# A change to a kernel

A Trainium2 kernel in raw Bass. Each change is traced through the code before it is run; then its result is given, and at the end why.

## The inputs

From the reference program:

~~~python
D_MODEL = 1024
BATCH = 1
SEQ = 256
DEPTH = 1
GRID_W = 64
N_META = 16
EPS = 1e-6
NA_HEADS = 8
NA_HEAD_DIM = 64
NA_WIDTH = NA_HEADS * NA_HEAD_DIM
NA_WIN_H = 8
NA_WIN_W = 16
HG_HEADS = 4
HG_DK = 128
HG_DV = 128
HG_KDIM = HG_HEADS * HG_DK
HG_VDIM = HG_HEADS * HG_DV
HG_CHUNK = 16
D_FF = 4 * D_MODEL
IN_SPLIT = (NA_WIDTH, NA_WIDTH, NA_WIDTH,
            HG_KDIM, HG_KDIM, HG_KDIM, HG_VDIM, HG_VDIM,
            D_MODEL, D_MODEL)
IN_COLS = sum(IN_SPLIT)
DEPTH_2 = 2
CHUNK = 64
POOL_WINDOWS = (2, 4, 8, 16)
POOL_GROUP = D_MODEL // 4
POOL_WIDTH = 4 * POOL_GROUP
SGU_LEN = 128
SGU_HEAD_DIM = 128
SGU_WIDTH = D_MODEL
SGU_HEADS = SGU_WIDTH // SGU_HEAD_DIM
GLA_HEADS = 4
GLA_KW = D_MODEL // 2
GLA_VW = D_MODEL
GLA_DK = GLA_KW // GLA_HEADS
GLA_DV = GLA_VW // GLA_HEADS
GLA_RANK = 16
GLA_TAU = 16.0
SB_HEAD_DIM = 128
SB_WIDTH = D_MODEL
SB_HEADS = SB_WIDTH // SB_HEAD_DIM
SB_QBLOCK = 128
EVEN_IN = sum(EVEN_SIZES)
ODD_IN = sum(ODD_SIZES)
N_ODD = DEPTH_2 // 2
def setup_inputs(seed=0):
    out = dict(first_inputs(seed))
    for name, value in second_inputs(seed + 1).items():
        if name != "x":
            out[name + "_2"] = value
    return out
def setup_inputs(seed=0):
    import zlib
    import numpy as np
    out = dict(_drawn_inputs(seed))
    spreads = {}
    factors = {'hg_norm': 3.026,
     'na_rpb': 6.484,
     'hg_lb_logits': 3.232,
     'pool_scale_2': 4.539,
     'sgu_norm_g_2': 8.0,
     'sgu_b_2': 3.517,
     'gla_gate_b_2': 7.006,
     'gla_norm_g_2': 8.0}
    for name, (base, spread) in spreads.items():
        noise = np.random.default_rng([zlib.crc32(name.encode()), seed]).standard_normal(out[name].shape)
        drawn = base * np.exp(spread * noise) if base else spread * noise
        out[name] = __import__('jax').numpy.asarray(drawn.astype(out[name].dtype))
    for name, factor in factors.items():
        out[name] = (out[name] * factor).astype(out[name].dtype)
    return out
~~~

## The kernel

This version passes the check below. Parts that the changes do not touch are left out, as marked.

~~~python
from contextlib import ExitStack
import numpy as np
import concourse.bass as bass
from concourse import mybir
F32 = mybir.dt.float32
F32R = mybir.dt.float32r
U8 = mybir.dt.uint8
ALU = mybir.AluOpType
ACT = mybir.ActivationFunctionType
AX = mybir.AxisListType
EPS = 1e-6
NRAW = 6
# ... lines 13 to 28 left out
def in_order(cols, parts, two):
    todo = [(i, q) for i in range(cols) for q in range(parts)]
    return sorted(todo, key=lambda iq: (iq[0] // 2, iq[1], iq[0]) if iq[0] < 2 else (iq[0], 0, 0)) if two else todo
BY_TURNS = ("o", "up0", "a", "qk")
def plan():
    out = []
    def mat(name, c0, c1, k0=0, nk=8, w=256, two=False):
        n = 1024 // w
        for i, q in in_order((c1 - c0) // w, nk // n, two):
# ... lines 38 to 46 left out
    mat("w_na_out", 0, 1024, nk=4)
    mat("w_in", 5632, 6144)
    mat("w_hg_out", 0, 1024, nk=4)
# ... lines 50 to 102 left out
SHARE = {n: k for k, names in SHARED.items() for n in names}
class Counts:
    def __init__(self, sem):
        self.sem, self.sems, self.n, self.last, self.value, self.by = sem, {}, {}, {}, {}, {}
# ... lines 107 to 114 left out
    def up(self, name, *events):
        key = SHARE.get(name, name)
        assert self.by.setdefault(key, self.owner) == self.owner, name
        self.n[key] = self.last[name] = self.n.get(key, 0) + 1
        for ev in events:
            assert not self.known or self.value[name, ev] == self.n[key], (name, ev)
            self.value[name, ev] = self.n[key]
        return self.of(name), 1
    def at(self, name, event):
        return self.of(name), self.value[name, event] if self.known else self.value.get((name, event), 1)
    def now(self, name):
        return self.of(name), self.last[name]
    def second(self):
        self.n, self.last, self.known = {}, {}, True
# ... lines 129 to 137 left out
    def wait_ge(self, sem, value):
        if self.reached.get(sem.name, 0) < value:
            self.reached[sem.name] = value
            self.real.wait_ge(sem, value)
# ... lines 142 to 161 left out
    def scalar_tensor_tensor(self, *a, **k):
        return self.real.scalar_tensor_tensor(*a, **k)
# ... lines 164 to 173 left out
class Walk:
# ... lines 175 to 190 left out
    def tiles(self, label, name, c0, c1, start, unit, leave, k0=0, nk=8, width=256, t0=0):
        nb, kn = width // 128, 8 if width == 128 else 4
        for n, q in in_order((c1 - c0) // width, nk // kn, label in BY_TURNS):
# ... lines 194 to 196 left out
            j = self.unit_of[name, k0 + kn * q, c0 + width * n]
            self.feed(j)
            unit(j, kn * q, kn, tiles)
            self.between()
            self.step()
            if kn * (q + 1) == nk:
                leave(tiles)
                self.left |= {(label, t) for t in tiles}
    def rows(self, label, name, c0, c1, start, unit, leave):
        width = min(512, c1 - c0)
        kn = 1024 // width
        for col in range(c0, c1, width):
            start(col - c0)
            for q in range(0, 8, kn):
                j = self.unit_of[name, q, col]
                self.feed(j)
                unit(j, q, kn, width, col - c0)
                self.between()
                if q + kn < 8:
# ... lines 216 to 241 left out
def build(nc, ws, par, cst, msk, xt, xk, biasd, negwd, late, bsd, wtd, crd, out):
# ... lines 243 to 246 left out
    with ExitStack() as ctx:
# ... lines 248 to 252 left out
        up, at, now = c.up, c.at, c.now
# ... lines 254 to 342 left out
        XA = (XAh[:, :, 16:272], XAl[:, :, 16:272])
# ... lines 344 to 396 left out
        def bk(*key):
            return banks[bank_of[key]] if c.known or key in bank_of else banks[0]
        AT_ONCE = ("mlp", "even", "fin", "odd")
        ALONE = ("k", "oo2", "zf", "a", "qk", "glr")
        def tile(label, t, n=256):
            if label in ALONE:
                return bk(label, t)[:, 0:n]
            return bk(label.rstrip("0123") if label[:4] == "down" else label, t // 2)[
                :, 256 * (t % 2):256 * (t % 2) + 256]
# ... lines 406 to 437 left out
        def last_unit(name, k0, c):
            return "unit", unit_of[name, k0, c]
# ... lines 440 to 446 left out
        def halves(a, b):
# ... lines 448 to 467 left out
        def sync_program(e):
            c.start("sp")
            e.dma_start(P[:, :], par).then_inc(one["par"], 16)
            for n in range(3):
                e.dma_start(hK[:, 2 * n:2 * n + 2, :], xk[:, 2 * n:2 * n + 2, :]).then_inc(x_sem[n], 16)
# ... lines 473 to 475 left out
            for i in range(1, len(items)):
                if i == 2:
                    e.dma_start(hK[:, 6:8, :], xk[:, 6:8, :]).then_inc(x_sem[3], 16)
# ... lines 479 to 498 left out
        def tensor_program(e):
# ... lines 500 to 505 left out
            class Banks:
                def __init__(self, base):
                    self.base, self.freed, self.i = base, [()] * 4, 0
                def take(self, *key):
                    while self.freed[self.i % 4] is None:
                        self.i += 1
                    n = self.i % 4
                    self.i += 1
                    for event in self.freed[n]:
                        e.wait_ge(*at(*event))
                    self.freed[n] = None
                    bank_of[key] = self.base + n
                    return banks[self.base + n]
                def give(self, key, *events):
                    self.freed[bank_of[key] - self.base] = events
            main, side = Banks(0), Banks(4)
            def three(dst, a, b, first, last, low_first):
                for n, (i, j) in enumerate([(1, 0), (0, 0), (0, 1)] if low_first else [(0, 1), (0, 0), (1, 0)]):
                    m = e.matmul(dst, a[i], b[j], start=first and n == 0, stop=last and n == 2)
                return m
            def three_wide(dst, a, b, first, last):
                width = dst.shape[1]
                for n, (i, j) in enumerate([(0, 1), (0, 0), (1, 0)]):
                    for c in range(0, width, 256):
                        m = e.matmul(dst[:, c:c + 256], a[i], b[j][:, c:c + 256], start=first and n == 0 and c == 0,
                                     stop=last and n == 2 and c + 256 == width)
                return m
            def two_wide(dst, a, b, first, last):
                width = dst.shape[1]
                for n in range(2):
                    for c in range(0, width, 256):
                        m = e.matmul(dst[:, c:c + 256], a, b[n][:, c:c + 256], start=first and n == 0 and c == 0,
                                     stop=last and n == 1 and c + 256 == width)
                return m
            def t_tiles(label, name, c0, c1, X, ready, freed, k0=0, nk=8, n0=0, n1=256, width=256, xk=0, t0=0,
                        ring_of=lambda t: main):
                if label not in ALONE:
                    t_pairs(label, name, c0, c1, X, ready, freed, main, k0, t0, None, nk, n0, xk)
                    return
# ... lines 545 to 550 stand in the diff
                    else:
                        e.wait_ge(*low_at(j))
# ... lines 553 to 559 stand in the diff
                        for event in ready(xk + q + k):
                            e.wait_ge(*at(*event))
                        s = slice(128 * b, 128 * b + 128)
                        last = q + k == nk - 1
                        m = three(bk(label, t)[:, 0:n1 - n0], (hi[:, k, s], lo[:, k, s]),
                                  (X[0][:, xk + q + k, n0:n1], X[1][:, xk + q + k, n0:n1]),
                                  q + k == 0, last, True)
# ... lines 567 to 572 stand in the diff
                w.tiles(label, name, c0, c1, start, unit, leave, k0, nk, width, t0)
            def first(label, name, X, site):
                t_tiles(label, name, 0, 1024, X, unnormed(site), lambda t: [(label + "_scaled", t)], n1=258,
                        ring_of=lambda t: side if t in (4, 5) else main)
            def t_pairs(label, name, c0, c1, X, ready, freed, ring, k0=0, t0=0, group=None, nk=8, n0=0, xk=0):
                base = label if group is None else label[:-1]
                opens, ends = group in (None, 0), group in (None, 3)
                of, cols = (in_halves, both_halves) if X is XU else (lambda x: x, lambda x: x[:, n0:n0 + 256])
                def start(tiles):
                    if opens:
                        ring.take(base, tiles[0] // 2)
                def unit(j, q, kn, tiles):
                    e.wait_ge(*low_at(j))
                    hi, lo = (x.rearrange("p (k n) -> p k n", n=256) for x in half(j))
                    for k in range(4):
                        for event in ready(xk + q + k):
                            e.wait_ge(*at(*event))
                        for b, t in enumerate(tiles):
                            s = slice(128 * b, 128 * b + 128)
                            m = three(of(tile(label, t)), (hi[:, k, s], lo[:, k, s]),
                                      (cols(X[0][:, xk + q + k, :]), cols(X[1][:, xk + q + k, :])),
                                      opens and q + k == 0 and b == 0, ends and q + k == nk - 1 and b == 1, True)
                    m.then_inc(*up("mm", *[("unit", j)] + [(label, t) for t in tiles] * (q + 4 == nk)))
                def leave(tiles):
                    if ends:
                        ring.give((base, tiles[0] // 2), *[event for t in tiles for event in freed(t)])
                w.tiles(label, name, c0, c1, start, unit, leave, k0, nk, t0=t0)
            def t_rows(label, name, c0, c1, X, ready, freed, tokens):
                def start(col):
                    for b in range(len(tokens)):
                        main.take(label, col, b)
                def unit(j, q, kn, width, col):
                    e.wait_ge(*low_at(j))
                    hi, lo = (x.rearrange("p (k n) -> p k n", n=width) for x in half(j))
                    for b, (t0, t1) in enumerate(tokens):
                        for k in range(kn):
                            for event in ready(q + k):
                                e.wait_ge(*at(*event))
                            last = q + k == 7
                            if t0 == META2:
                                e.wait_ge(*at("meta2", 0))
                                m = two_wide(bk(label, col, b)[0:t1 - t0, 0:width], XAh[:, q + k, t0:t1],
                                             (lo[:, k, :], hi[:, k, :]), q + k == 0, last)
                            else:
                                m = three_wide(bk(label, col, b)[0:t1 - t0, 0:width],
                                               (X[0][:, q + k, t0:t1], X[1][:, q + k, t0:t1]),
                                               (hi[:, k, :], lo[:, k, :]), q + k == 0, last)
                            ends = [(label, col, b)] * last + [("unit", j)] * (k == kn - 1 and b == len(tokens) - 1)
                            if ends:
                                m.then_inc(*up("mm", *ends))
# ... lines 623 to 625 left out
                w.rows(label, name, c0, c1, start, unit, leave)
            def square_sum(site, k, *freed):
                if k == 5 or site in AT_ONCE:
                    side.take("sums", site)
# ... lines 630 to 636 left out
            def square_sums(site, last, *freed, todo=((5,), (6, 7))):
                todo = list(todo)
                def go():
                    if todo and last in w.left:
                        for k in todo.pop(0):
# ... lines 642 to 650 left out
            X, XM = XA, (XAh, XAl)
            units = []
            def mean_squares():
                units.append(0)
                if len(units) == 3:
                    sums.clear()
                    e.wait_ge(*at("cleared", 3))
                    ps = side.take("sums", "mix")
# ... lines 659 to 668 left out
            def attention():
                for s in range(10):
                    if s < 8:
                        if s % 2 == 0:
                            pair = [side.take("scores", s + i) for i in range(2)]
# ... lines 674 to 684 left out
                    if 1 <= s <= 8:
                        S, ps = sP[(s - 1) % 3], side.take("turn", s - 1)
# ... lines 687 to 694 left out
                    if 2 <= s <= 9:
                        if s % 2:
                            p = s // 2 - 1
                            ps = side.take("pv", p)
# ... lines 699 to 701 left out
                            for b in range(2):
                                z, n = slice(0, 80) if b else slice(64, 112), slice(128 * b, 128 * b + 128)
# ... lines 704 to 716 left out
            ps = side.take("rcol")
# ... lines 718 to 726 left out
            t_tiles("zb", "w_in", 2560, 3072, X, X_of("mix"), lambda t: [("tanh", ("zb", t))])
            t_tiles("qh", "w_in", 1536, 2048, X, X_of("mix"), lambda t: [("silu", ("qh", t))])
            w.drain()
            def recurrence():
                yield
                def levels(g):
                    for b in LEVELS:
                        yield
                        ps = side.take("level", g, b)
# ... lines 736 to 764 left out
                for hh in range(4):
                    ps = side.take("ro", hh)
# ... lines 767 to 776 left out
                    if hh % 2 == 0:
                        side.take("rsum", hh // 2)
# ... lines 779 to 793 left out
            t_tiles("g20", "w_in", 3584, 5632, X, X_of("mix"), g20_free)
            w.steps = 2
            t_tiles("na", "w_na_out", 0, 1024, (B0h, B0l),
                    lambda k: [("na_high", k), ("na_low", k)], lambda t: [("na_mix", t)], nk=4)
            t_tiles("g20", "w_in", 5632, 6144, X, X_of("mix"), g20_free, t0=16)
            w.drain()
            t_tiles("hg", "w_hg_out", 0, 1024, (B0h, B0l),
                    lambda k: [("hg_high", k - 4), ("hg_low", k - 4)], lambda t: [("hg_mix", t)], nk=4, xk=4)
            square_sums("mlp", ("up0", 1), ("rs", "mlp"), todo=((), (7,)))
# ... lines 803 to 815 left out
            square_sums("even", ("down3", 7), ("rs", "even"), todo=((), (7,)))
# ... lines 817 to 825 left out
            t_rows("vn", "even_in", 2048, 3072, X, X_of("even"), lambda b, col: [("vn", (col, b))], HALVES)
            def pool_product(n):
                j = unit_of["pool_w", 4 * n, 0]
                e.wait_ge(*low_at(j))
                hi, lo = (x.rearrange("p (k n) -> p k n", n=256) for x in half(j))
                for t in range(4 * n, 4 * n + 4):
                    if t % 2 == 0:
                        main.take("pw", t // 2)
                    s, g = slice(128 * (t % 2), 128 * (t % 2) + 128), t // 2
                    for k in range(2):
# ... lines 836 to 838 left out
                        m = three(tile("pw", t), (hi[:, kk, s], lo[:, kk, s]),
                                  (B1h[:, 2 * g + k, 0:256], B1l[:, 2 * g + k, 0:256]), k == 0 and t % 2 == 0,
                                  k == 1 and t % 2 == 1, True)
                    if t % 2:
                        m.then_inc(*up("mm", ("pw", t - 1), ("pw", t), *[("unit", j)] * (t % 4 == 3)))
                        main.give(("pw", t // 2), ("ya0", t - 1), ("ya0", t))
            def sgu():
                for hh in range(8):
                    ps = side.take("sgu", hh)
# ... lines 848 to 856 left out
            t_tiles("ga", "even_in", 3072, 4096, X, X_of("even"), lambda t: [("silu", ("ga", t))])
            sums.clear()
            t_tiles("u", "even_in", 1024, 1536, X, X_of("even"), lambda t: [("zu", t)])
            pool_product(0)
            t_tiles("u", "even_in", 1536, 2048, X, X_of("even"), lambda t: [("zu", t)], t0=4)
            pool_product(1)
            w.drain()
            square_sums("fin", ("u", 7), ("rs", "fin"), todo=((), (7,)))
            t_tiles("gb", "even_in", 4096, 5120, X, X_of("even"), lambda t: [("silu", ("gb", t))])
# ... lines 866 to 868 left out
            square_sums("odd", ("eo1", 7), ("rs", "odd"), todo=((), (7,)))
            t_tiles("eo1", "even_out", 0, 1024, (B1h, B1l), lambda k: [("yb0_high", k), ("yb0_low", k)],
                    lambda t: [("h_eo", (1, t))], k0=8)
            def odd_first():
                for step in range(1, 12):
                    if step == 6:
                        ps = [side.take("lr", g) for g in range(2)]
                        e.wait_ge(*at("glr", 0))
                        e.wait_ge(one["late"], 16)
                        for j in range(2):
                            for g in range(2):
                                rows = slice(32 * g, 32 * g + 32)
# ... lines 881 to 887 left out
            def go_sum(hh):
                if hh % 2 == 0:
                    side.take("gsum", hh // 2)
# ... lines 891 to 893 left out
            def gla():
                for _ in range(5):
                    yield
                for hh in range(4):
                    ps = side.take("gs", hh)
# ... lines 899 to 914 left out
                    ps = side.take("go", hh)
                    e.wait_ge(*at("gla_at", hh))
                    e.wait_ge(*at("gv", (512 * (hh // 2), 1)))
                    for v in range(2):
                        vs = slice(256 * hh + 128 * v, 256 * hh + 128 * v + 128)
# ... lines 920 to 938 left out
            def low_rank(j, q, kn, tiles):
                e.wait_ge(*at("beside", 0))
                w2 = half(j)[0].rearrange("p (k n) -> p k n", n=128)
                for k in range(8):
                    for event in unnormed("odd")(k):
                        e.wait_ge(*at(*event))
# ... lines 945 to 947 left out
                m.then_inc(*up("mm", ("glr", 0), ("unit", j)))
            def low_rank_done(tiles):
                side.give(("glr", 0), ("glr_norm", 0))
            w.tiles("glr", "odd_in", 2048, 2176, lambda tiles: side.take("glr", 0), low_rank, low_rank_done, width=128)
            first("qk", "odd_in", F0, "odd")
            sums.clear()
            t_rows("gv", "odd_in", 1024, 2048, X, X_of("odd"), lambda b, col: [("gv", (col, b))], HALVES)
            w.steps = 2
            t_tiles("gcd", "odd_in", 5136, 7184, X, X_of("odd"), lambda t: [("silu", ("gcd", t))])
            w.drain()
            w.steps = 1
            def breaking(hh):
                j, p = hh % 2, hh // 2
                qq, kk, vv = kqv[p % 3]
                ps = side.take("sz", hh)
# ... lines 963 to 965 left out
                e.matmul(ps[:, 256:384], kk[:, j, 128:256], qq[:, j, 128:256], start=True,
                         stop=True).then_inc(*up("sz", hh))
                side.give(("sz", hh), ("sb_z", hh))
                yield
                ps = side.take("after", hh)
                e.wait_ge(*at("sb_high", hh))
                e.wait_ge(*at("sb_low", hh))
                e.wait_ge(*at("neg", 0))
                hi, lo = slp[hh % 2]
                for n, part in enumerate((lo, hi)):
                    e.matmul(ps[:, 0:384], neg[:, 128:256], part[:, :], start=n == 0, stop=False)
                    m = e.matmul(ps[:, 128:256], neg[:, 0:128], part[:, 256:384], start=False,
                                 stop=n == 1)
                m.then_inc(*up("after", hh))
                side.give(("after", hh), ("sb_sum", hh))
                yield
                ps = side.take("sov", hh)
                e.wait_ge(*at("sb_w", hh))
                e.wait_ge(*at("sb_v", (p, 1)))
                e.matmul(ps[:, 0:256], vv[:, 0, 128 * j:128 * j + 128], zs[hh % 3][:, 0:256], start=True, stop=False)
                e.matmul(ps[:, 128:256], vv[:, 1, 128 * j:128 * j + 128], zs[hh % 3][:, 256:384], start=False,
                         stop=True).then_inc(*up("sov", hh))
                side.give(("sov", hh), ("yb1", hh))
                yield
            for p in range(4):
                t_tiles(f"sq{p}", "odd_in", 2064 + 256 * p, 2320 + 256 * p, X, X_of("odd"),
                        lambda t: [("sb_q", 2 * p + t)])
                t_tiles(f"sk{p}", "odd_in", 3088 + 256 * p, 3344 + 256 * p, X, X_of("odd"),
                        lambda t: [("sb_k", 2 * p + t)])
                t_rows(f"sv{p}", "odd_in", 4112 + 256 * p, 4368 + 256 * p, X, X_of("odd"),
                       lambda b, col: [("sb_v", (p, b))], HALVES)
                w.side.append(in_turn(breaking(2 * p), breaking(2 * p + 1)))
# ... lines 998 to 1005 stand in the diff
                        e.wait_ge(*at("sq_add", ("out", 5)))
                    else:
                        e.wait_ge(*at("sq", ("out", 6) if k == 6 else ("out", 7, b)))
                    e.matmul(bk("sums", ("out", b))[:, n], cst_("ones"), sq_of("out", 0 if k == 5 else k)[:, n],
                             start=k == 5, stop=k == 7).then_inc(*up("sums", ("out", k, b)))
            def first_six():
                if ("oo1", 5) in w.left:
                    sums.clear()
                    last_sum(5)
            sums.append(first_six)
# ... lines 1016 to 1023 stand in the diff
            tables = []
            def table(name):
                if tables[-1:] != [name]:
                    e.preload_act_table_set(name)
                    tables.append(name)
            def feed_for(j):
                for i, u, it in feed.until(j + 1 + LEAD):
                    if it[0] == "m":
                        e.wait_ge(*landed(i))
                        if u >= NSPLIT:
                            e.wait_ge(*at("mm", ("unit", u - NSPLIT)))
                        if u == 0:
                            e.copy(half(u)[0][:, 512:1024], slot(i)[:, 512:1024]).then_inc(*up("high", u))
                        else:
                            e.copy(half(u)[0], slot(i)).then_inc(*up("high", u))
            w = Walk(unit_of, feed_for, nothing)
            class Ring:
                def __init__(self, n):
                    self.freed, self.i = [()] * n, 0
                def take(self):
                    while self.freed[self.i % len(self.freed)] is None:
                        self.i += 1
                    n = self.i % len(self.freed)
                    self.i += 1
                    for event in self.freed[n]:
                        e.wait_ge(*at(*event))
                    self.freed[n] = None
                    return n
                def give(self, n, *events):
                    self.freed[n] = events
            squares, thr = Ring(4), Ring(2)
            def tiles(label, name, c0, c1, leave, **k):
                w.tiles(label, name, c0, c1, nothing, nothing, leave, **k)
            def tanh_of(label, t, ps, event):
                n = thr.take()
                e.wait_ge(*at("mm", (label, t)))
                e.activation(th[n][:, 0:ps.shape[1]], ps, ACT.Tanh, scale=0.5).then_inc(*up("tanh", event))
                th_at[event] = n
# ... lines 1062 to 1068 left out
            def to(label, dst, name, event, scale=None, n=256):
                def leave(ts):
                    for t in ts:
                        e.wait_ge(*at("mm", (label, t)))
                        if scale is None:
                            e.copy(dst(t), tile(label, t, n)).then_inc(*up(name, event(t)))
                        else:
                            e.mul(dst(t), tile(label, t, n), scale(t)).then_inc(*up(name, event(t)))
                return leave
            def square(site, k, event, scale=1.0):
                n = squares.take()
                e.wait_ge(*at(*event))
# ... lines 1081 to 1095 left out
            def unnormed_high(site, dst, k, event, scale):
                e.wait_ge(*at(*event))
# ... lines 1098 to 1102 left out
            def shifted_high(site, layer, k):
                e.wait_ge(*at("xn", (site, k)))
                e.wait_ge(*at("mm", xa_end[site]))
# ... lines 1106 to 1174 left out
            def v_out(col):
                for b in range(3):
                    e.wait_ge(*at("mm", ("v", 0, b)))
# ... lines 1178 to 1180 left out
            def meta_rows(label, N, M):
                def leave(col):
                    for b in range(3):
                        d, n = (M[:, :], 32) if b == 0 else (N[:, b - 1, :], 128)
                        e.wait_ge(*at("mm", (label, col, b)))
# ... lines 1186 to 1209 left out
            def recurrence():
                yield
                def levels(g):
# ... lines 1213 to 1216 left out
                    last = None
                    for b in LEVELS:
                        if 0 < b < 256:
                            fh, bh, kfh, kbh, xh, yh = (halves(z, b) for z in (
# ... lines 1221 to 1224 left out
                            else:
                                e.wait_ge(*at("f_up", (g, last)))
                                e.wait_ge(*at("k_up", (g, last)))
                            e.wait_ge(*at("level", (g, last)))
# ... lines 1229 to 1232 left out
                        last = b
# ... lines 1234 to 1244 left out
                for hh in range(4):
                    n = squares.take()
# ... lines 1247 to 1268 left out
            def g20(ts):
                for t in ts:
# ... lines 1271 to 1274 left out
                    e.wait_ge(*at("mm", ("g20", t)))
# ... lines 1276 to 1278 left out
            tiles("na", "w_na_out", 0, 1024, nothing, nk=4)
            tiles("g20", "w_in", 5632, 6144, g20, t0=16)
            w.drain()
            def mixed(ts):
                for t in ts:
                    e.wait_ge(*at("mixed", t))
                    e.wait_ge(*at("mm", xa_end["x2"]))
                    e.copy(XAh[:, t, 16:272], gna[:, t, :]).then_inc(*up("x2_high", t))
            tiles("hg", "w_hg_out", 0, 1024, mixed, nk=4)
# ... lines 1288 to 1295 left out
            def up_to(label, g):
                def leave(ts):
                    for t in ts:
                        n = thr.take()
                        e.wait_ge(*at("mm", (label, t)))
# ... lines 1301 to 1303 left out
                    for t in ts:
                        m = u_slots.take()
# ... lines 1306 to 1309 left out
                        e.wait_ge(*at("mm", u_end[g]))
# ... lines 1311 to 1328 left out
            def down_out(ts):
                for t in ts:
                    if t == 0:
                        e.wait_ge(*at("gain", 0))
                        e.wait_ge(*at("mm", b_end["xu", "even"]))
# ... lines 1334 to 1362 left out
            def pool_side():
                for g in range(4):
                    for _ in range(3 + g // 2):
                        yield
                    for n in range(2):
                        e.wait_ge(*at("pf", g))
                        e.wait_ge(*at("mm", b_end["p"]))
                        e.copy(B1h[:, 2 * g + n, 0:256], pf[g % 2][:, n, :]).then_inc(*up("p_high", 2 * g + n))
            w.side.append(pool_side())
            def straight(label, dst):
                def leave(col):
                    for b in range(2):
                        e.wait_ge(*at("mm", (label, col, b)))
# ... lines 1376 to 1400 left out
            def pool_product(n):
                feed_for(unit_of["pool_w", 4 * n, 0])
                for t in range(4 * n, 4 * n + 4):
                    e.wait_ge(*at("ya0", t))
                    e.wait_ge(*at("mm", b_end["ya0"]))
# ... lines 1406 to 1411 left out
            def yb0_high(t):
                e.wait_ge(*at("yb0", t))
                e.wait_ge(*at("mm", b_end["yb0"]))
# ... lines 1415 to 1429 left out
            def eo_out(ts):
                for t in ts:
                    if t == 0:
                        e.wait_ge(*at("mm", b_end["xu", "odd"]))
# ... lines 1434 to 1467 left out
            def gla():
                a1, a2, a3, ki = ([flat(wide(x, g)) for g in range(2)] for x in (A1, A2, A3, KI))
                def growing(g):
                    e.wait_ge(*at("scan", g))
                    e.activation(a1[g], a3[g], ACT.Exp, scale=1.0 / 16).then_inc(*up("decay", ("up", g)))
                    e.activation(flat(wide(dl, g)),
                                 wide(A3, g).rearrange("p h (c t) -> p (h c) t", t=64)[:, :, 63:64].rearrange(
                                     "p c o -> p (c o)"), ACT.Exp, scale=1.0 / 16).then_inc(*up("decay", ("ends", g)))
# ... lines 1476 to 1488 left out
                for hh in range(4):
                    yield
                    yield
                    ns = [squares.take() for v in range(2)]
# ... lines 1493 to 1511 left out
                for j in range(8):
# ... lines 1513 to 1515 left out
                    e.wait_ge(*at("mm", b_end["ya1"]))
# ... lines 1517 to 1556 left out
            def late_high(hh):
                e.wait_ge(*at("yb1", hh))
                e.wait_ge(*at("mm", b_end["yb1"]))
                e.copy(B1h[:, hh, 0:256], vt_of("yb1", hh)[:, 0:256]).then_inc(*up("yb1_high", hh))
            for p in range(4):
                qq, kk, vv = kqv[p % 3]
                def sb_to(label, dst, name, scale):
                    def leave(ts):
                        for t in ts:
                            e.wait_ge(*at("mm", (label, t)))
# ... lines 1567 to 1570 left out
                def sb_rows(col):
                    for b in range(2):
                        e.wait_ge(*at("mm", (f"sv{p}", 0, b)))
# ... lines 1574 to 1582 left out
            def oo_out(ts):
                for t in ts:
                    if t == 7:
                        n = squares.take()
# ... lines 1587 to 1596 left out
            tiles("oo2", "odd_out", 768, 1024, oo_out, k0=8, t0=6)
            e.wait_ge(*at("xn", ("odd", 7)))
            for b in range(2):
                n = slice(128 * b, 128 * b + 128)
# ... lines 1601 to 1605 left out
        def vector_program(e):
            c.start("dve")
            feed = Feed(items)
            def feed_for(j):
                for i, u, it in feed.until(j + 1 + AHEAD):
                    if it[0] == "m":
                        e.wait_ge(*at("high", u))
                        hi, lo = half(u)
                        c = slice(512 if u == 0 else 0, 1024)
                        e.tensor_tensor(lo[:, c], slot(i)[:, c], hi[:, c].bitcast(F32), ALU.subtract).then_inc(
                            *up("low", u))
                        if it[5] == 128:
                            hi, lo = (z.rearrange("p (k n) -> p k n", n=16)[:, 1::2, :] for z in (hi, lo))
                            e.wait_ge(*now("low"))
                            e.tensor_copy(hi, lo).then_inc(*up("beside", 0))
# ... lines 1621 to 1638 left out
            def take_vt(*key):
                n = vnext[0] % 3
                vnext[0] += 1
                for event in vfreed[n]:
                    e.wait_ge(*at(*event))
                vt_at[key] = n
                return vt[n]
            def free_vt(key, *events):
                vfreed[vt_at[key]] = events
            def low(dst, v, high, name, event):
                e.wait_ge(*at(*high))
                e.tensor_tensor(dst[1], v, dst[0].bitcast(F32), ALU.subtract).then_inc(*up(name, event))
# ... lines 1651 to 1658 left out
            def shifted_tokens(site, layer, gain, rs, step):
# ... lines 1660 to 1664 left out
                for k in MADE[site].get(step, ()):
                    e.wait_ge(*at("rs", site))
                    if k < 3:
                        for event in vfreed[k]:
                            e.wait_ge(*at(*event))
# ... lines 1670 to 1678 left out
            def times_norm(label, t, dst, rs):
                e.wait_ge(*at("mm", (label, t)))
# ... lines 1681 to 1685 left out
            for k in range(8):
# ... lines 1687 to 1690 left out
                if k == 0:
                    e.wait_ge(*at("first_high", 0))
                    hi, lo = half(0)
                    e.tensor_tensor(lo[:, 0:512], slot(0)[:, 0:512], hi[:, 0:512].bitcast(F32), ALU.subtract).then_inc(
# ... lines 1695 to 1741 left out
            def silu_of(label, t, dst, event):
                e.wait_ge(*at("tanh", (event[0], event[1] | 1)))
                e.scalar_tensor_tensor(dst, th_of(event)[:, 0:256], 1.0, tile(label, t), ALU.add,
                                       ALU.mult).then_inc(*up("silu", event))
            def k_out(ts):
                for t in ts:
                    e.wait_ge(*at("mm", ("k", t)))
                    e.wait_ge(*at("rs", "mix"))
                    e.tensor_tensor(kT[:, t, 0:272], bk("k", t)[:, 0:272], rsK[:, 0:272], ALU.mult).then_inc(*up("kT", t))
            def q_out(ts):
                for t in ts:
                    e.wait_ge(*at("mm", ("q", t)))
# ... lines 1754 to 1781 left out
            def attention():
# ... lines 1783 to 1790 left out
                def score(hh):
# ... lines 1792 to 1798 left out
                    e.tensor_reduce(nm[:, 0:2], S[:, :].rearrange("p (b n) -> p b n", b=2), AX.X, ALU.max,
# ... lines 1800 to 1828 left out
            def gates(label, d, f_, k_):
                def leave(ts):
                    o = 16 if d == 0 else 0
                    for t in ts:
# ... lines 1833 to 1835 left out
                        todo = [(f_[:, t, :], tt[:, o:o + 256], "fb", "fa"), (k_[:, t, :], tt[:, o:o + 256], "nkc", "kc")]
                        if d == 0:
                            todo += [(fm[:, 0, t, :], tt[:, 0:16], "fb", "fa"), (fm[:, 1, t, :], tt[:, 0:16], "nkc", "kc")]
                        for dst, x, by, plus in todo:
# ... lines 1840 to 1852 left out
            def recurrence():
                yield
                def levels(g):
# ... lines 1856 to 1858 left out
                    for b in LEVELS:
                        if b == 0:
                            e.tensor_tensor(Xl[g][:, :, :], KF, KB, ALU.add).then_inc(*up("xl", g))
                        elif b < 256:
                            fh, bh, tf, tb = (halves(z, b) for z in (F_, B_, TF[:, :, :], TB[:, :, :]))
# ... lines 1864 to 1917 left out
            def na_mix(ts):
                for t in ts:
                    e.wait_ge(*at("mm", ("na", t)))
# ... lines 1921 to 1923 left out
            tiles("na", "w_na_out", 0, 1024, na_mix, nk=4)
            tiles("g20", "w_in", 5632, 6144, g20, t0=16)
            w.drain()
            def hg_mix(ts):
                for t in ts:
                    e.wait_ge(*at("mm", ("hg", t)))
# ... lines 1930 to 1938 left out
            tiles("hg", "w_hg_out", 0, 1024, hg_mix, nk=4)
            def add_to_h(label, name, event, scale):
                def leave(ts):
                    for t in ts:
                        ps = tile(label, t)
                        e.wait_ge(*at("mm", (label, t)))
                        e.scalar_tensor_tensor(h[:, t, 16:272], ps, scale(t), h[:, t, 16:272], ALU.mult,
                                               ALU.add).then_inc(*up(name, event(t)))
# ... lines 1947 to 1952 left out
            def up_low(g):
                def leave(ts):
                    for t in ts:
                        hi, lo = u_parts(g)
                        low((hi[:, t, 0:256], lo[:, t, 0:256]), u2_of(g, t)[:, :], ("u_high", (g, t)), "u_low", (g, t))
                return leave
            def down_out(ts):
                for t in ts:
                    v = take_vt("down", t)
                    e.wait_ge(*at("mm", ("down3", t)))
# ... lines 1963 to 2025 left out
            def late(name, j, n):
                hi, lo = (B0, B1)[n]
                low((hi[:, j, 0:256], lo[:, j, 0:256]), vt_of(name, j)[:, 0:256], (name + "_high", j),
# ... lines 2029 to 2047 left out
            def pool_product(n):
                feed_for(unit_of["pool_w", 4 * n, 0])
                for t in range(4 * n, 4 * n + 4):
                    v = take_vt("ya0", t)
                    e.wait_ge(*at("mm", ("pw", t)))
# ... lines 2053 to 2059 left out
            def gated_u(ts):
                for t in ts:
                    e.wait_ge(*at("mm", ("u", t)))
# ... lines 2063 to 2083 left out
            gate1 = lambda t: adaT[:, 1, 16 + t:17 + t]
# ... lines 2085 to 2108 left out
            def odd_first():
                for step in range(1, 12):
                    if step == 4:
                        e.wait_ge(*at("mm", ("glr", 0)))
# ... lines 2113 to 2141 left out
            def gla():
                a1, a2, q, k, ki = ([flat(wide(x, g)) for g in range(2)] for x in (A1, A2, gq, gk, KI))
                def queries(g):
                    z = wide(A3, g)[:, :, 63:64]
                    ends = bass.AP(z.tensor, z.offset, [list(z.ap[0]), [64, 8], [0, 64]])
                    e.wait_ge(*at("scan", g))
                    e.tensor_tensor(wide(A2, g).rearrange("p h (c t) -> p (h c) t", t=64), ends,
# ... lines 2149 to 2216 left out
            def breaking(hh):
# ... lines 2218 to 2223 left out
                hi, lo = slp[hh % 2]
                e.wait_ge(*at("sb_high", hh))
                e.tensor_tensor(lo[:, :], l[:, :], hi[:, :].bitcast(F32), ALU.subtract).then_inc(*up("sb_low", hh))
                yield
                e.wait_ge(*at("after", hh))
                e.tensor_tensor(z[:, :], bk("after", hh)[:, 0:384], z[:, :], ALU.add).then_inc(*up("sb_sum", hh))
                dz = z[:, :].rearrange("p (a c) -> p a c", c=128)[:, 0::2, :]
                e.wait_ge(*now("sb_sum"))
                e.tensor_tensor(dz, dz, bc(cst_("negsb"), [[0, 2], [1, 128]]), ALU.add).then_inc(*up("sb_masked", hh))
                yield
                v = take_vt("yb1", hh)
                e.wait_ge(*at("sov", hh))
                e.wait_ge(*at("silu", ("gcd", 8 + hh)))
                e.scalar_tensor_tensor(v[:, 0:256], bk("sov", hh)[:, 0:256], 0.5, gd[:, hh, :], ALU.mult,
                                       ALU.mult).then_inc(*up("yb1", hh))
                free_vt(("yb1", hh), ("yb1_low", hh))
                owed.append(hh)
                if len(owed) > 1:
                    late("yb1", owed.pop(0), 1)
                yield
            for p in range(4):
                tiles(f"sq{p}", "odd_in", 2064 + 256 * p, 2320 + 256 * p, nothing)
                tiles(f"sk{p}", "odd_in", 3088 + 256 * p, 3344 + 256 * p, nothing)
                rows(f"sv{p}", "odd_in", 4112 + 256 * p, 4368 + 256 * p)
                w.side.append(in_turn(breaking(2 * p), breaking(2 * p + 1)))
            e.wait_ge(*at("ada_out", (1, 2)))
            tiles("oo0", "odd_out", 0, 1024, add_to_h("oo0", "h_oo", lambda t: (0, t), gate1))
            w.drain()
            while owed:
                late("yb1", owed.pop(0), 1)
            for t in range(8):
                e.wait_ge(*at("h_oo", (0, t)))
# ... lines 2256 to 2265 stand in the diff
            e.tensor_scalar(gc[:, 7, :], h[:, 7, 16:272], par_("final_g", 7), None, ALU.mult).then_inc(*up("gained7", 0))
            for g in range(4):
                b, k = g // 2, 4 * (g % 2)
                n = slice(128 * b, 128 * b + 128)
                e.wait_ge(*at("rs", ("out", b)))
                e.wait_ge(*at("gained", min(k + 3, 6)))
                if k:
                    e.wait_ge(*at("gained7", 0))
                e.tensor_tensor(go2[:, b, k:k + 4, :], gc[:, k:k + 4, n], bc(rsB[:, n], [[0, 4], [1, 128]]),
                                ALU.mult).then_inc(*up("out", g))
        def gpsimd_program(e):
            c.start("pool")
            w = Walk(unit_of, nothing, nothing)
            def tiles(label, name, c0, c1, leave=nothing, **k):
                w.tiles(label, name, c0, c1, nothing, nothing, leave, **k)
            def rows(label, name, c0, c1):
                w.rows(label, name, c0, c1, nothing, nothing, nothing)
            def squares(*sites):
                def leave(ts):
                    for site in sites:
                        for t in ts:
                            if 1 <= t < (8 if site in AT_ONCE else 6):
                                a, b = sq_of(site, 0), sq_of(site, t)
                                e.wait_ge(*at("sq", (site, t)))
                                if t > 1:
                                    e.wait_ge(*at("sq_add", (site, t - 1)))
                                e.tensor_tensor(a[:, 0:256], a[:, 0:256], b[:, 0:256], ALU.add).then_inc(
                                    *up("sq_add", (site, t)))
                return leave
            def scaled(n):
                for _ in range(n):
                    yield
# ... lines 2298 to 2332 left out
            def recurrence():
# ... lines 2334 to 2344 left out
                def levels(g):
# ... lines 2346 to 2351 left out
                    last = None
                    for b in LEVELS:
                        if 0 < b < 128:
                            kfh, kbh, tf, tb = (halves(z, b) for z in (KF, KB, TF[:, :, :], TB[:, :, :]))
                            if b == 1:
                                e.wait_ge(*at("xl", g))
                            else:
                                e.wait_ge(*at("f_up", (g, last)))
# ... lines 2360 to 2364 left out
                        last = b
# ... lines 2366 to 2380 left out
            tiles("na", "w_na_out", 0, 1024, nk=4)
            tiles("g20", "w_in", 5632, 6144, t0=16)
            w.drain()
            tiles("hg", "w_hg_out", 0, 1024, nk=4)
# ... lines 2385 to 2425 left out
            def gla():
                def far(g):
# ... lines 2428 to 2432 left out
                    e.wait_ge(*at("decay", ("ends", g)))
# ... lines 2434 to 2481 left out
            tiles("oo2", "odd_out", 768, 1024, k0=8, t0=6)
        sq_at, th_at, u_at, vt_at = {}, {}, {}, {}
        def sq_of(*key):
            return sq[sq_at.get(key, 0)]
        def th_of(event):
            return th[th_at.get(event, 0)]
        def u2_of(*key):
            return u2[u_at.get(key, 0)]
        def vt_of(*key):
            return vt[vt_at.get(key, 0)]
# ... lines 2492 to 2529 left out
def kernel(**inputs):
# ... lines 2531 to 2539 left out
    for n, it in enumerate(items):
        if it[0] == "m":
            _, name, k, nk, c, w = it
            ws[n] = mats[name][128 * k:128 * (k + nk), c:c + w].reshape(nk, 128, w).transpose(1, 0, 2).reshape(128, -1)
# ... lines 2544 to 2564 left out
    for b in range(2):
        for j, key in enumerate(keys[b]):
            if key >= 0:
                q = slice(128 * b, 128 * b + 128)
                dc = np.clip(col[key] - col[q], -15, 15) + 15
                bias[:, :, 208 * b + j] = x["na_rpb"][0][:, row[key] - row[q] + 7, dc].T
                first = np.clip(col[q] - 8, 0, 48)
                negw[:, 208 * b + j] = np.where((col[key] >= first) & (col[key] < first + 16), 0.0, -1e30)
# ... lines 2573 to 2578 left out
    arrays = {"ws": ws, "par": par, "cst": cst, "msk": msk, "xt": xt, "xk": xt[:, :, own], "bias": bias, "negw": negw, "late": late,
# ... lines 2580 to 2589 left out
~~~

## The check

Each version is built for the chip and then run in the instruction-level simulator with its race detector on. The run must end, and the outputs must be finite and agree with the reference within bounds. A version can fail by a data race, a semaphore race, a deadlock, NaN or inf, wrong values, a read of memory that it has not written, or a refusal by the build. The simulator fills memory that was never written with NaN and refuses most reads of bytes that still belong to an earlier tile.

## Change 1, to the kernel above

~~~diff
--- before.py
+++ after.py
@@ -545,6 +545,8 @@
                 def start(tiles):
                     for t in tiles:
                         ring_of(t).take(label, t)
+                    if label == "oo2":
+                        ring_of(8).take(label, 8)
                 def unit(j, q, kn, tiles):
                     if j == 0:
                         e.wait_ge(*at("first_low", 0))
@@ -553,7 +555,7 @@
                     hi, lo = (x.rearrange("p (k n) -> p k n", n=width) for x in half(j))
                     todo = [(k, b, t) for k in range(kn) for b, t in enumerate(tiles)]
                     if label == "oo2":
-                        todo.sort(key=lambda z: z[1])
+                        todo = [(k, 0, 6) for k in range(kn)]
                     for k, b, t in todo:
                         if j == 0 and k == 2 and b == 0:
                             e.wait_ge(*low_at(j))
@@ -567,6 +569,18 @@
                         ends = [(label, t)] * last + [("unit", j)] * (k == kn - 1 and b == len(tiles) - 1)
                         if ends:
                             m.then_inc(*up("mm", *ends))
+                    if label == "oo2":
+                        for part in range(2):
+                            n = slice(128 * part, 128 * part + 128)
+                            for k in range(kn):
+                                for event in ready(xk + q + k):
+                                    e.wait_ge(*at(*event))
+                                last = q + k == nk - 1
+                                m = three(bk(label, 7 + part)[:, n], (hi[:, k, 128:256], lo[:, k, 128:256]),
+                                          (X[0][:, xk + q + k, n], X[1][:, xk + q + k, n]), q + k == 0, last, True)
+                                ends = [(label, 7 + part)] * last + [("unit", j)] * (part == 1 and k == kn - 1)
+                                if ends:
+                                    m.then_inc(*up("mm", *ends))
                 def leave(tiles):
                     for t in tiles:
                         ring_of(t).give((label, t), *freed(t))
@@ -998,8 +1012,8 @@
             t_tiles("oo0", "odd_out", 0, 1024, (B0h, B0l), lambda k: [("ya1_high", k), ("ya1_low", k)],
                     lambda t: [("h_oo", (0, t))])
             w.drain()
-            def last_sum(k):
-                for b in range(2):
+            def last_sum(k, halves=(0, 1)):
+                for b in halves:
                     n = slice(128 * b, 128 * b + 128)
                     if k == 5:
                         side.take("sums", ("out", b))
@@ -1016,8 +1030,9 @@
             for label, c0, c1 in (("oo1", 0, 768), ("oo2", 768, 1024)):
                 t_tiles(label, "odd_out", c0, c1, (B1h, B1l), lambda k: [("yb1_high", k), ("yb1_low", k)],
                         lambda t: [("h_oo", (1, t))], k0=8, t0=c0 // 128)
-            for k in (6, 7):
-                last_sum(k)
+            for b in range(2):
+                last_sum(6, (b,))
+                last_sum(7, (b,))
         def scalar_program(e):
             c.start("act")
             feed = Feed(items)
@@ -2256,10 +2271,10 @@
             tiles("oo1", "odd_out", 0, 768, add_to_h("oo1", "h_oo", lambda t: (1, t), gate1), k0=8)
             def last_pair(ts):
                 add_to_h("oo2", "h_oo", lambda t: (1, t), gate1)(ts[:-1])
-                e.wait_ge(*at("mm", ("oo2", 7)))
                 for b in range(2):
+                    e.wait_ge(*at("mm", ("oo2", 7 + b)))
                     x = h[:, 7, 16 + 128 * b:144 + 128 * b]
-                    e.scalar_tensor_tensor(x, tile("oo2", 7)[:, 128 * b:128 * b + 128], gate1(7), x, ALU.mult,
+                    e.scalar_tensor_tensor(x, tile("oo2", 7 + b)[:, 128 * b:128 * b + 128], gate1(7), x, ALU.mult,
                                            ALU.add).then_inc(*up("h_oo", (1, 7, b)))
             tiles("oo2", "odd_out", 768, 1024, last_pair, k0=8, t0=6)
             e.wait_ge(*now("h_oo"))
~~~

### Trace

1. The hunks in order.
   - `start` in `t_tiles`: for label "oo2" it takes a third bank of the `main` ring under the key ("oo2", 8).
   - `todo` for "oo2": it now lists tile 6 only.
   - New loop in `unit`: tile 7 is computed as two parts of 128 columns, into bank ("oo2", 7) columns 0:128 and bank ("oo2", 8) columns 128:256. It adds the mm event ("oo2", 8).
   - `last_sum` gets an argument `halves`, with a default of both.
   - The final sums run in the order (6,0), (7,0), (6,1), (7,1) on semaphore "sums" and the two `side` banks.
   - Vector `last_pair`: each half waits for ("oo2", 7 + b) and reads the bank of that name.

2. Bank allocation. `ring_of` defaults to `main`, which has four banks. "oo0" is not in `ALONE`, so it goes through `t_pairs` and takes four banks, one per pair, then gives each. "oo1" covers 0 to 768, so it takes three. If oo0 used x, x+1, x+2, x+3, then oo1 used x, x+1, x+2. For oo2, tile 6 takes x+3 (freed by h_oo (0,6) and (0,7)), tile 7 takes x (h_oo (1,0) and (1,1)), and the new key takes x+1 (h_oo (1,2) and (1,3)). Can `while self.freed[...] is None` spin for ever? All three oo1 banks were given by `ring.give` in `leave`, and x+3 by oo0, so at least three entries are not None. It closes.

3. Can the added wait on h_oo (1,3) deadlock? Vector's `add_to_h("oo1", ...)` makes that event after mm ("oo1", 2) and ("oo1", 3), both incremented before TensorE reaches oo2's `start`. Vector needs nothing of oo2's products before it. Its feed ahead needs "high" of later units, and Scalar's "high" waits for `landed(i)` and for mm of unit u - NSPLIT. The values of the constants are left out, but TensorE has finished every oo1 unit here. No cycle forms.

4. The event of each pair covers both tiles, since `give` collects `for t in tiles for event in freed(t)`. Vector has therefore finished reading bank x+1 before the first write under ("oo2", 8). No PSUM collision arises at the reuse.

5. The products for tile 6. Width 256 gives kn = 4, so `unit` runs with q = 0 and q = 4. In the first trip todo is (0,0,6) to (3,0,6). `b == len(tiles) - 1` is 0 == 1, false, so no unit event comes from this loop. At q = 4, k = 3, `last` is true and mm gets ("oo2", 6). The mm increment for the unit must then come from the new loop.

6. The new loop, q = 0: part 0 runs k = 0..3 with no event. Part 1 at k = 3 has ends = [("unit", j)], one increment. At q = 4: part 0, k = 3 increments for ("oo2", 7). Part 1, k = 3 increments once for ("oo2", 8) and ("unit", j). The unit event thus stands on the last matmul that reads the weights. The Trainium skill's tensor engine page says matmuls start and complete in program order, so the slot is not released early.

7. Weights and moving operand. `hi[:, k, 128:256]` equals s for b = 1 in the old loop, which is tile 7. X is (B1h, B1l) with xk = 0, and n is 0:128 or 128:256 of the former 0:256. The ready events yb1_high and yb1_low for q + k are waited for again before use. Shapes: 128 by 128 stationary, 128 moving columns, output 128 columns. The kernel's `breaking` already gives matmul 128-column operands and outputs. The output fits one 2 KiB bank, and the operand start at column 128 is a multiple of 4 bytes.

8. Accumulation flags. Would a first flag on one half clear the bits of the other? The Trainium skill's PSUM page states that `first_mm` clears the whole bank over the written quadrants. Here the two halves lie in banks x and x+1, so part 1's start at q + k == 0 cannot clear part 0's bits. Each bank sees one start and then 8 × 3 matmuls, split over the two units. In the second unit q + k is 4 or more, so nothing restarts. Had both halves shared a bank, part 1's start would have clobbered part 0's sum; the separate `take` closes this.

9. Name clashes inside `unit`: the new `n`, `part` and `last` are local, and `n0`, `n1`, `nk`, `kn` are not overwritten. `k` from the first loop is not used later except through the new loops.

10. Vector's reads. `tile("oo2", 8)` goes through `if label in ALONE` to `bk("oo2", 8)[:, 0:256]`, and `128 * b` with b = 1 selects 128:256, exactly the columns written. For b = 0 bank 7's columns 0:128 are read. Columns 128:256 of bank 7 and 0:128 of bank 8 are not written for oo2, and no printed line reads them. Scalar's `oo_out` body is left out; the printed split event h_oo (1, 7, b) is the one available for its halves.

11. Concurrency. When mm reaches the ("oo2", 7) value, TensorE is still writing bank 8 while Vector reads bank 7. The PSUM page forbids two engines on one bank and quadrant at once; these are different banks. Tile 6's bank is likewise separate from both.

12. Counting of events. `up` records value["mm", ("oo2", 8)] in the first pass, and the second pass asserts the same count, with the same loops. `at` falls back to 1 only in the first pass. `leave` gives only keys 6 and 7; bank 8 stays taken, but the later takes printed (`"sums"`) are on `side`, and "oo2" is the last user of `main`.

13. `last_sum(5)` in `first_six` keeps both halves, so it still takes ("out", 0) and ("out", 1) and starts each bank. Afterwards each bank gets k = 6 and then k = 7, with stop at 7. The order inside each bank is unchanged, and `up("sums", ("out", k, b))` gives values in the new order, taken up by name through `at`.

14. Could the new sum order lock? TensorE now waits for sq ("out", 7, 0) before doing (6, 1). Scalar makes that square from h after h_oo (1, 7, 0). It would lock only if Scalar's slot for tile 7 were released by sums (6, 1). The ring has four slots and the take for 7 follows that for 6, so it looks at the next slots first; squares 1 to 5 are released by sq_add. The bodies are left out, but no printed line ties 7's slot to 6's sum.

15. After sums (7, 0) Scalar may read the bank of half 0 while TensorE writes half 1's bank. These were two separate `side.take` calls, neither given back between, so the banks differ. The Scalar lines that wait are left out; the loop `for b in range(2)` runs per half.

16. Weighing. The riskiest new access is TensorE's write to the third main bank with its own start flag, beside Vector's early read of bank 7. It is closed by `ring_of(8).take(label, 8)`, which waits for h_oo (1,2) and (1,3) and gives a separate bank. Counts, columns and names agree on both sides. The remaining doubt lies in Scalar's unprinted tail. The forecast is that the version passes.

Verdict before the run: it passes the check (chance of passing: 90 in 100).

### Result

The version passed the check.

## Why change 1 passed

A near version failed with a data race:

~~~text
PsumBankConflict: PSUM bank conflict (core 0): DVE READ(bank2) and the earlier PE WRITE(bank2) both use PSUM bank 2, partitions 0-31, and nothing orders them: the earlier instruction is PE instruction #6673 and engine DVE is only synchronized with PE instructions through #6670.
Prior Instruction I-8282 :  PE Matmult out=[dt.float32@bank2_set+128:[[512, 128], [1, 128]]] in=[dt.float32r@B1l_set+1152:[[2112, 128], [1, 128]], dt.float32r@wh_set+3328:[[5280, 128], [1, 128]]] start_tensor_calc=False stop_tensor_calc=False tile_size=(128, 128) tile_position=(0, 0) 
[cut]
~~~

From that version to this one:

~~~diff
--- before.py
+++ after.py
@@ -546,4 +546,6 @@
                     for t in tiles:
                         ring_of(t).take(label, t)
+                    if label == "oo2":
+                        ring_of(8).take(label, 8)
                 def unit(j, q, kn, tiles):
                     if j == 0:
@@ -554,7 +556,6 @@
                     todo = [(k, b, t) for k in range(kn) for b, t in enumerate(tiles)]
                     if label == "oo2":
-                        todo.sort(key=lambda z: z[1])
-                    split = todo[kn:] if label == "oo2" and q + kn == nk else []
-                    for k, b, t in todo[:len(todo) - len(split)]:
+                        todo = [(k, 0, 6) for k in range(kn)]
+                    for k, b, t in todo:
                         if j == 0 and k == 2 and b == 0:
                             e.wait_ge(*low_at(j))
@@ -569,14 +570,16 @@
                         if ends:
                             m.then_inc(*up("mm", *ends))
-                    for half_of in range(2) if split else ():
-                        n = slice(128 * half_of, 128 * half_of + 128)
-                        for k, b, t in split:
-                            for event in ready(xk + q + k):
-                                e.wait_ge(*at(*event))
-                            s = slice(128 * b, 128 * b + 128)
-                            m = three(bk(label, t)[:, n], (hi[:, k, s], lo[:, k, s]),
-                                      (X[0][:, xk + q + k, n], X[1][:, xk + q + k, n]),
-                                      False, half_of == 1 and k == kn - 1, True)
-                        m.then_inc(*up("mm", *[(label, 7, half_of)] + [("unit", j)] * half_of))
+                    if label == "oo2":
+                        for part in range(2):
+                            n = slice(128 * part, 128 * part + 128)
+                            for k in range(kn):
+                                for event in ready(xk + q + k):
+                                    e.wait_ge(*at(*event))
+                                last = q + k == nk - 1
+                                m = three(bk(label, 7 + part)[:, n], (hi[:, k, 128:256], lo[:, k, 128:256]),
+                                          (X[0][:, xk + q + k, n], X[1][:, xk + q + k, n]), q + k == 0, last, True)
+                                ends = [(label, 7 + part)] * last + [("unit", j)] * (part == 1 and k == kn - 1)
+                                if ends:
+                                    m.then_inc(*up("mm", *ends))
                 def leave(tiles):
                     for t in tiles:
@@ -2270,7 +2273,7 @@
                 add_to_h("oo2", "h_oo", lambda t: (1, t), gate1)(ts[:-1])
                 for b in range(2):
-                    e.wait_ge(*at("mm", ("oo2", 7, b)))
+                    e.wait_ge(*at("mm", ("oo2", 7 + b)))
                     x = h[:, 7, 16 + 128 * b:144 + 128 * b]
-                    e.scalar_tensor_tensor(x, tile("oo2", 7)[:, 128 * b:128 * b + 128], gate1(7), x, ALU.mult,
+                    e.scalar_tensor_tensor(x, tile("oo2", 7 + b)[:, 128 * b:128 * b + 128], gate1(7), x, ALU.mult,
                                            ALU.add).then_inc(*up("h_oo", (1, 7, b)))
             tiles("oo2", "odd_out", 768, 1024, last_pair, k0=8, t0=6)
~~~

The easiest place to break is tile 7's early half read. Vector reads the first 128 columns while TensorE is still producing the other 128. The Trainium skill's PSUM page forbids two engines in one bank and 32-partition quadrant at once, disjoint columns included. The extra `ring_of(8).take(label, 8)` gives the second half its own bank, and `tile("oo2", 7 + b)` reads the matching one.

The near version kept both halves in one bank: `m = three(bk(label, t)[:, n], ...)`, with an increment after each half. Its Vector wait `("oo2", 7, b)` with b = 0 covers only the first half. The message fits: a DVE read of bank2 is ordered through PE #6670, while PE #6673 writes `bank2_set+128`, the second half's columns. The cut message does not name the DVE instruction; it is likely the b = 0 `scalar_tensor_tensor`. #6673 is three past #6670, which fits the last matmul of the second half's first `three`.

In the kernel before the change, one wait on `("oo2", 7)` preceded both reads, so TensorE had finished the whole tile. Separate banks also let each half start with its own first flag without clearing the other's bits. The reused banks are safe because `take` waits for the `h_oo` events of oo1's pairs.

On a chip. No chip run of this version is shown, and a pass in the simulator leaves that open.

The trace in hindsight. The forecast was right. Steps 8, 10 and 11 decided it: two banks, matching columns and names, and Vector's read in a different bank from TensorE's write. 

Step 14 rested on left-out Scalar bodies for how square slots are released, and step 15 on Scalar's unprinted sum reads. The pass settles both doubts for the simulator only: the order (6,0), (7,0), (6,1), (7,1) did not lock or conflict.

To carry over. When a wait is split so that a reader takes part of a PSUM tile before the rest is written, check that the two parts lie in different banks or different 32-partition quadrants, since disjoint columns of one bank and quadrant still conflict, and that each wait and read names its own part.
